# A change to a kernel

A Trainium2 kernel in raw Bass. Each change is traced through the code before it is run; then its result is given, and at the end why.

## The inputs

From the reference program:

~~~python
D_MODEL = 1024
BATCH = 1
SEQ = 256
DEPTH = 2
N_A_LAYERS = DEPTH // 2
N_B_LAYERS = DEPTH - N_A_LAYERS
D_FF = 4 * D_MODEL
NORM_EPS = 1e-6
CHUNK = 128
SGU_WIDTH = D_MODEL
SGU_GROUPS = 8
SGU_GROUP_DIM = SGU_WIDTH // SGU_GROUPS
N_HEADS = 16
N_KV_HEADS = 4
HEADS_PER_GROUP = N_HEADS // N_KV_HEADS
HEAD_DIM = D_MODEL // N_HEADS
CMP_BLOCK = 32
CMP_STRIDE = 16
CMP_HIDDEN = 4 * HEAD_DIM
SEL_BLOCK = 64
N_SELECT = 16
WINDOW = 512
Q_BLOCK = 16
N_BRANCH = 3
FORCE_SCORE = 1e4
DEPTH_2 = 1
GRID_W = 64
CTX_LEN = 256
D_MIX = D_MODEL
GLA_WIDTH = D_MIX // 2
GLA_HEADS = 4
GLA_DV = GLA_WIDTH // GLA_HEADS
GLA_DK = GLA_DV // 2
GLA_QK = GLA_HEADS * GLA_DK
GLA_LOWRANK = 16
GLA_TAU = 16.0
GLA_CHUNK = 64
SC_WIDTH = D_MIX - GLA_WIDTH
D_FF_2 = 2816
EPS = 1e-6
COL_K = 0
COL_V = COL_K + GLA_QK
COL_AF = COL_V + GLA_WIDTH
COL_AB = COL_AF + GLA_LOWRANK
COL_Q = COL_AB + GLA_LOWRANK
COL_OG = COL_Q + GLA_QK
COL_SB = COL_OG + GLA_WIDTH
COL_SC = COL_SB + SC_WIDTH
def setup_inputs(seed=0):
    out = dict(first_inputs(seed))
    for name, value in second_inputs(seed + 1).items():
        if name != "x":
            out[name + "_2"] = value
    return out
def setup_inputs(seed=0):
    import zlib
    import numpy as np
    out = dict(_drawn_inputs(seed))
    spreads = {}
    factors = {'a_ln_b': 3.484,
     'cmp_b1': 5.343,
     'cmp_b2': 3.077,
     'ctx_2': 3.372,
     'b_ada_2': 4.681,
     'g_post_mix_2': 3.356,
     'g_post_ffn_2': 3.361,
     'b_af_2': 5.338,
     'b_ab_2': 5.387,
     'g_head_2': 8.0,
     'b_sc_2': 32.502,
     'b_cf_2': 8.0}
    for name, (base, spread) in spreads.items():
        noise = np.random.default_rng([zlib.crc32(name.encode()), seed]).standard_normal(out[name].shape)
        drawn = base * np.exp(spread * noise) if base else spread * noise
        out[name] = jnp.asarray(drawn.astype(out[name].dtype))
    for name, factor in factors.items():
        out[name] = (out[name] * factor).astype(out[name].dtype)
    return out
~~~

## The kernel

This version passes the check below. Parts that the changes do not touch are left out, as marked.

~~~python
import concourse.bass as bass
from concourse import mybir
F32 = mybir.dt.float32
F32R = mybir.dt.float32r
BF16 = mybir.dt.bfloat16
I8 = mybir.dt.int8
ALU = mybir.AluOpType
ACT = mybir.ActivationFunctionType
AX = mybir.AxisListType
P = 128
T = 256
D = 1024
# ... lines 13 to 50 left out
    def last_use(self, bank, before=None):
# ... lines 52 to 57 left out
def build(nc, I, out, upto="ffn2"):
# ... lines 59 to 65 left out
    S0, G0A, S0B, S1, G0B, SKV, G1A, S1B, G1B, S2, G2A, S2B, G2B = range(13)
    CTX = 13
    GATES = (G0A, G0B, G1A, G1B, G2A, G2B)
    CHUNKS = [4 if b in GATES else 8 for b in range(13)]
    FIRST = [sum(CHUNKS[:b]) for b in range(14)]
    PE_BATCHES = (S0, G0A, S0B, S2, G2B)
# ... lines 72 to 91 left out
    if has("gmlp"):
        M_V, M_U, M_AO = [], [], []
        for j in range(12):
# ... lines 95 to 101 left out
            else:
                M_AO.append(pl.m(rows(I["a_w_out"][0], 2 * (j - 8)), 0))
    M_FF = {}
# ... lines 105 to 108 left out
    def ffn_loads(f):
        pl.restart()
        win, wout = I["ff_w_in"][f], I["ff_w_out"][f]
        M_FF[f] = pl.m(cols(win, 0))
# ... lines 113 to 120 left out
    if has("attn"):
# ... lines 122 to 126 left out
        for n, (src, mids, width) in enumerate([(kv_cols(j), 1, CH) for j in (4, 3, 5)] + q_cols[0:1] +
# ... lines 128 to 135 left out
        M_BO = [pl.m(rows(I["b_w_out"][0], 2 * j), 0) for j in range(4)]
    if has("ffn1"):
        ffn_loads(1)
    if has("gla"):
# ... lines 140 to 149 left out
        WO_ORDER = (2, 3, 0, 1)
        M_WO = [pl.m(rows(I["w_out_2"][0], 2 * j), 0) for j in WO_ORDER]
# ... lines 152 to 165 left out
    at = [16512]
# ... lines 167 to 297 left out
    alx = r("alx", [33, T])
    alc = r("alc", [33, T])
# ... lines 300 to 337 left out
    def sem(name):
        if name not in sems:
            sems[name] = nc.alloc_semaphore(name)
        return sems[name]
    raw_full = [sem(f"raw_full{i}") for i in range(RAW)]
    s_hi, s_lo, s_mm = sem("hi_ready"), sem("lo_ready"), sem("chunk_multiplied")
# ... lines 344 to 356 left out
    COEFS = {S0: (A_N0, C_NORM[0][0]), G0A: (G_N1, C_NORM[0][1]), S0B: (A_N2, C_NORM[0][2]), G0B: (G_N3, C_NORM[0][3]),
             S1: (A_N4, C_NORM[1][0]), SKV: (A_KV, C_KVN), G1A: (G_N5, C_NORM[1][1]), S1B: (A_N6, C_NORM[1][2]),
             G1B: (G_N7, C_NORM[1][3]), S2: (A_N8, C_PREMIX), CTX: (A_N9, C_PREMIX), G2A: (G_N10, C_POSTMIX),
             S2B: (A_N11, C_PREFFN), G2B: (G_N12, C_POSTFFN)}
# ... lines 361 to 367 left out
    s_sqx, s_xd, s_xT = sem("x_squares"), sem("norm_diagonal"), sem("x_normed_and_transposed")
    s_t, s_hh, s_h = sem("modulated"), sem("h_hi_ready"), sem("h_ready")
    s_diag, s_gmm, s_gain = sem("gain_diagonal"), sem("gain_rows_multiplied"), sem("gain_rows_ready")
    s_v, s_root = sem("half_of_the_squares"), sem("roots_ready")
    s_lv, s_lr, s_vn = sem("v_variance_ready"), sem("v_rsqrt_guess"), sem("v_normed")
    s_wsT, s_wTc, s_wT = sem("ws_transposed"), sem("ws_copied"), sem("ws_masked")
    s_mix, s_oa = sem("mixed"), sem("gmlp_out_split")
    s_fsq, s_fh, s_fact = sem("ffn_squared"), sem("ffn_hi"), sem("ffn_act_ready")
    s_out = sem("out_stored")
    s_ht, s_htT = sem("cmp_hidden_rows"), sem("cmp_hidden_transposed")
    s_bsh = [sem("k_cmp_shifted"), sem("v_cmp_shifted")]
    s_kcp, s_asm, s_aw = sem("keys_doubled"), sem("attention_masks_ready"), sem("cmp_weights_loaded")
    s_blk, s_hid, s_w2, s_kv = sem("cmp_blocks_split"), sem("cmp_hidden"), sem("cmp_second"), sem("keys_values_ready")
    s_gtT, s_gexp = sem("gates_turned"), sem("gates_exponentials")
    s_S, s_Sev, s_cx, s_nb, s_exp = (sem("scores"), sem("scores_evacuated"), sem("cmp_scores_shifted"), sem("max_ready"),
                                     sem("exp_done"))
    s_T, s_Tev, s_O = sem("probs_transposed"), sem("probs_copied"), sem("heads_done")
    s_om, s_osum, s_oT, s_oev, s_oh = (sem("heads_scaled"), sem("branches_summed"), sem("pairs_transposed"),
                                       sem("pairs_evacuated"), sem("pairs_split"))
# ... lines 387 to 392 stand in the diff
    s_B, s_qe, s_qi = sem("decays_cumulated"), sem("state_decays"), sem("q_for_states")
    s_D, s_Ex, s_E, s_lev, s_A = (sem("level_differences"), sem("level_decays"), sem("level_operands"),
                                  sem("level_multiplied"), sem("attention_filled"))
    s_cm, s_cvh, s_cv, s_msr = sem("conv_multiplied"), sem("conv_high_ready"), sem("conv_split"), sem("gla_mean_squares_read")
    s_l4, s_r4 = sem("gla_mean_squares_logged"), sem("gla_rsqrt_guess")
    s_o4, s_o2, s_ms4, s_gs = sem("gla_heads_done"), sem("gla_squares"), sem("gla_mean_squares"), sem("gla_out_split")
    s_ue, s_tap, s_sil, s_fa, s_chi, s_cact = (sem("conv_input_ready"), sem("taps_added"), sem("conv_silu"),
                                               sem("conv_gated"), sem("conv_hi"), sem("conv_act_ready"))
    d_ch, a_ch, g_ch = sem("vector_chain"), sem("scalar_chain"), sem("gpsimd_chain")
    U_GMLP, U_FF0, U_ATT, U_FF1, U_GLA, U_FF2 = range(6)
    N_UPD = [0, 1, 2, 3, 4, 5, 6][stage_n]
    GAIN_BANKS = {U_GMLP: (5, 6), U_FF0: (6, 4), U_ATT: (6, 6), U_FF1: (6, 4), U_GLA: (4, 5), U_FF2: (7, 5)}
    NPAIR = NH // 2
    PART = {(0, 0): 0, (0, 1): P, (1, 0): 2 * P, (1, 1): 4 * P}
    def part(qt, br):
        return slice(PART[qt, br], PART[qt, br] + P * (qt + 1))
    def score_psum(hp, qt, br):
        c0 = [P * qt, (NCP + P) * qt + NCP][br == 0]
        return ps[2 * hp + br][:, c0:c0 + P * (qt + 1)]
# ... lines 412 to 431 left out
    with block:
# ... lines 433 to 469 left out
        def _(act):
# ... lines 471 to 502 left out
            def hi(m):
                full(act, pl.nm[m])
                if m >= SPL:
                    act.wait_ge(s_mm, m - SPL + 1)
                w = pl.width[m]
                act.activation(whi[:, m % SPL, 0:w], raw[:, pl.nm[m] % RAW, 0:w], ACT.Copy).then_inc(s_hi, 1)
            def splits(upto_m):
                while split_next[0] < min(upto_m, NM):
                    hi(split_next[0])
                    split_next[0] += 1
            def ada_row(b):
                ada_rows_ready(act, b)
                if b:
                    act.wait_ge(s_col, b)
                act.activation(stage[:, :], ps[ADA_BANK][:, :], ACT.Copy).then_inc(s_row, 1)
# ... lines 518 to 530 left out
            def y_squares(u, m, tt):
                for i in (2 * tt, 2 * tt + 1):
                    if i < 3:
                        act.wait_ge(s_yb, 3 * u + i + 1)
                    else:
                        act.wait_ge(s_mm, m + 1)
# ... lines 537 to 574 left out
            ada_row(S0)
            modulate(0, A_N0, S0, (s_xT, 0))
            splits(2)
            if has("gmlp"):
                for j in range(4):
                    m = M_V[j]
                    act.wait_ge(s_mm, m + 1)
                    act.activation(v_tm[:, :, 256 * j:256 * j + 256], ps[pl.bank[pl.um[m]]][:, :].rearrange("p (t n) -> p t n", t=2),
                                   ACT.Gelu_apprx_tanh).then_inc(s_mid, 1)
                    splits(m + 4)
                for j in range(4):
                    m = M_U[j]
                    if j == 1:
                        ada_row(G0A)
                    act.wait_ge(s_mm, m + 1)
                    act.activation(u_fm[:, 2 * j:2 * j + 2, :], ps[pl.bank[pl.um[m]]][:, :].rearrange("p (k t) -> p k t", t=T),
                                   ACT.Gelu_apprx_tanh).then_inc(s_mid, 1)
                    splits(min(m + 4, M_AO[0] + 1))
                    if j == 0:
# ... lines 594 to 603 stand in the diff
            def ffn(f, u):
                m0, c0 = M_FF[f], 16 * f
                u0 = pl.um[m0]
                def epi(c):
                    m = m0 + (2 * c - 1 if c else 0)
                    act.wait_ge(s_mm, m + 1)
                    if c0 + c > 0:
                        act.wait_ge(s_fh, c0 + c)
                        act.wait_ge(s_fsq, c0 + c)
                    act.activation(fr[:, :], ps[pl.bank[u0 + c]][:, :], ACT.Relu).then_inc(s_mid, 1)
                    act.wait_ge(s_mid, u0 + c + 1)
                    if c0 + c > 0:
                        act.wait_ge(s_fact, c0 + c)
                    act.activation(fm[:, :], fr[:, :], ACT.Square).then_inc(s_fsq, 1)
                for c in range(16):
                    epi(c)
                    if c >= 14:
                        gain_row(u, c - 14)
                    splits(m0 + min(2 * c + 4, 33))
                    if ends_at(f, c - 1) is not None:
                        ada_row(ends_at(f, c - 1))
# ... lines 625 to 646 left out
            if has("ffn0"):
                modulate(1, A_N2, S0B, (s_xT, 4))
                splits(M_FF[0] + 3)
                ffn(0, U_FF0)
            if has("attn"):
# ... lines 652 to 656 left out
                def evac(m, dst, view):
                    act.wait_ge(s_mm, m + 1)
# ... lines 659 to 661 left out
                for j, (m, fm_) in enumerate(((M_KC, kc_fm), (M_VC, vc_fm))):
# ... lines 663 to 684 left out
                for j in range(2):
                    act.wait_ge(s_mm, M_CW[j][1] + 1)
# ... lines 687 to 695 left out
                splits(M_BO[0] + 1)
# ... lines 697 to 699 left out
                splits(M_BO[1] + 1)
# ... lines 701 to 731 left out
                for p in range(NPAIR):
# ... lines 733 to 740 left out
                    if p == NPAIR - 2:
                        splits(M_BO[2] + 1)
                splits(M_BO[3] + 1)
# ... lines 744 to 746 left out
                ada_row(S1B)
                gain_row(U_ATT, 0)
                splits(M_BO[3] + 2)
                gain_row(U_ATT, 1)
                end_of_stage(U_ATT, M_BO[3])
            if has("ffn1"):
                modulate(4, A_N6, S1B, (s_xT, 12))
                splits(M_FF[1] + 3)
                ffn(1, U_FF1)
            if has("gla"):
# ... lines 757 to 760 left out
                def evac2(m, which, dst, func=ACT.Copy, scale=1.0, view=two):
                    if which == 0:
                        act.wait_ge(s_mm, m + 1)
# ... lines 764 to 771 left out
                evac2(M_AL, 0, alx[0:32, :], view=lambda b: b[0:32, 0:T])
                evac2(M_AL, 1, alc[0:32, :], view=lambda b: b[0:32, 0:T])
# ... lines 774 to 808 left out
                for n, (m, dst) in enumerate(((M_SX[1], ct[:, 2:4, :]), (M_SB[0], sbt[:, 0:2, :]), (M_SB[1], sbt[:, 2:4, :]))):
                    evac2(m, 0, dst)
                    splits(m + 4)
                    decays(2 * n + 2)
                    decays(2 * n + 3)
                evac2(M_OG[0], 0, og[:, 0:2, :], func=ACT.Silu)
                splits(M_OG[0] + 4)
                act.wait_ge(s_cm, 1)
                act.activation(cvh, sct[:, :, :], ACT.Copy).then_inc(s_cvh, 1)
                evac2(M_OG[1], 0, og[:, 2:4, :], func=ACT.Silu)
                splits(M_WO[0] + 3)
                act.wait_ge(s_o4, 1)
                for b in range(2):
                    ins = act.activation(o2[:, 2 * b:2 * b + 2, :], two(ps[O_BANKS[b]]), ACT.Square)
                ins.then_inc(s_o2, 1)
                act.wait_ge(s_ms4, 1)
                for b in range(2):
                    act.activation(n4[:, 2 * b:2 * b + 2, :], two(ps[MS_BANKS[b]]), ACT.Ln, bias=eps[:, 0:1], scale=D / P)\
                       .then_inc(s_l4, 1)
                act.wait_ge(s_l4, 2)
# ... lines 829 to 840 stand in the diff
                    if c:
                        act.wait_ge(s_tap, 8 * c)
                        act.wait_ge(s_sil, c)
                    bank = ps[6 + c % 2]
                    act.activation(ut[:, :, :], bank[:, :].rearrange("p (k t) -> p k t", t=T), ACT.Copy)
                    for k in range(2):
                        b_, w_ = C_BCF + 2 * c + k, C_WCF + 22 * 4 + 2 * c + k
                        ins = act.activation(cvt[:, k, :], bank[:, T * k:T * k + T], ACT.Identity,
                                             bias=vec[:, b_:b_ + 1], scale=vec[:, w_:w_ + 1])
                    ins.then_inc(s_ue, 1)
                    splits((M_GA[c + 1] if c + 1 < CF else M_DN[c]) + 1)
                    act.wait_ge(s_tap, 8 * c + 8)
                    if c:
                        act.wait_ge(s_fa, c)
                    act.activation(sl[:, :, :], cvt[:, :, :], ACT.Silu).then_inc(s_sil, 1)
                    splits(M_DN[c] + 1)
                    act.wait_ge(s_fa, c + 1)
                    act.activation(chi[:, c % 2, :], fa[:, :, :].rearrange("p k t -> p (k t)"), ACT.Copy).then_inc(s_chi, 1)
                for c in range(CF):
# ... lines 860 to 866 left out
        def _(dve):
# ... lines 868 to 909 left out
            def splits(upto_m):
                while split_next[0] < min(upto_m, NM):
                    n = next_load[0]
                    if pl.kind[n] == "M":
                        lo(pl.order[n])
                        split_next[0] += 1
                    elif not on_pe(pl.ab[pl.order[n]]):
                        mac(pl.order[n])
                    next_load[0] += 1
# ... lines 919 to 944 left out
            def update_x(u, e=None, between=None):
                def times_gain(i):
                    dve.wait_ge(s_sqy, 4 * u + i + 1)
                    if i < 2:
                        dve.wait_ge(s_gain, 2 * u + i + 1)
                    n = slice(512 * (i % 2), 512 * (i % 2) + 512)
                    dve.tensor_tensor(yg[:, i // 2, n], ps[i][:, :], gain[:, n], ALU.mult).then_inc(s_yg, 1)
                def half_of_y(tt):
                    dve.wait_ge(s_sqy, 4 * u + 2 * tt + 1)
                    first_half(ssy, tt)
                def norm_of_y(tt):
                    dve.wait_ge(s_sqy, 4 * u + 2 * tt + 2)
                    r, q = rsqrt(ssy, tt)
                    link(dve.tensor_tensor(rsy[:, tt:tt + 1], r, q, ALU.mult))
                def add(i):
                    dve.wait_ge(s_yg, 4 * u + i + 1)
                    tt, n = i // 2, slice(512 * (i % 2), 512 * (i % 2) + 512)
                    dve.scalar_tensor_tensor(out=x[:, tt, n], in0=yg[:, tt, n], scalar=rsy[:, tt:tt + 1], in1=x[:, tt, n],
                                             op0=ALU.mult, op1=ALU.add).then_inc(s_x, 1)
                for tt in range(2):
                    half_of_y(tt)
                    times_gain(2 * tt)
                    times_gain(2 * tt + 1)
                    norm_of_y(tt)
                    add(2 * tt)
                    add(2 * tt + 1)
                    if e is not None:
                        half_of_x(e, tt)
                        norm_tile(e, tt)
                    if not tt and between is not None:
                        mods(between)
# ... lines 976 to 997 left out
            def mods(b):
                dve.wait_ge(s_col, b + 1)
                n = 8 if b in GATES else 16
                grid = lambda a: a.rearrange("p (g n) -> p g n", n=4)
                bias = grid(vec[:, BIAS[b]:BIAS[b] + n])
                if b == S2:
                    dve.tensor_tensor(grid(mod[:, CTX, 0:n]), ada_sums(b, 1), bias, ALU.add)
                dve.tensor_tensor(grid(mod[:, b, 0:n]), ada_sums(b), bias, ALU.add).then_inc(s_read, 1)
                dve.wait_ge(s_read, b + 1)
                if b == S2:
                    coefs(CTX)
                coefs(b).then_inc(s_mod, 1)
                dve.wait_ge(s_mod, b + 1)
# ... lines 1011 to 1032 left out
            mods(S0)
# ... lines 1034 to 1038 left out
            if has("gmlp"):
# ... lines 1040 to 1055 left out
                mods(G0A)
# ... lines 1057 to 1066 left out
                splits(M_AO[0] + 1)
                dve.wait_ge(s_h, 8)
                dve.wait_ge(s_mid, pl.um[M_U[3]] + 1)
                dve.wait_ge(s_mm, M_U[3] + 1)
# ... lines 1071 to 1080 left out
                splits(M_AO[3] + 2)
                if not has("ffn0"):
                    update_x(U_GMLP)
            def ffn(f, u, gain_of):
                m0, c0 = M_FF[f], 16 * f
                mid0 = pl.um[m0]
                def epi(c):
                    dve.wait_ge(s_mid, mid0 + c + 1)
                    if c >= 3:
                        dve.wait_ge(s_mm, m0 + 2 * (c - 3) + 3)
# ... lines 1091 to 1094 left out
                for c in range(16):
                    epi(c)
                    splits(m0 + min(2 * c + 4, 33))
                    if ends_at(f, c - 2) is not None:
                        mods(ends_at(f, c - 2))
# ... lines 1100 to 1115 left out
            if has("ffn0"):
                update_x(U_GMLP, 1, S0B)
                split_h(1, hh, hl)
                splits(M_FF[0] + 3)
                ffn(0, U_FF0, G_N3)
            if has("attn"):
                update_x(U_FF0, 2, G1A)
# ... lines 1123 to 1126 left out
                def compress(j):
                    dve.wait_ge(s_bsh[j], 64)
                    if j:
                        dve.wait_ge(s_mm, M_VW + 1)
# ... lines 1131 to 1154 left out
                splits(M_BO[0] + 1)
# ... lines 1156 to 1204 left out
                dve.wait_ge(s_gexp, 1)
                link(dve.tensor_scalar(gate[:, :, :], gate[:, :, :], 1.0, None, ALU.add))
                link(dve.reciprocal(gate[:, :, :], gate[:, :, :]))
                g_ = gate[:, :, :].rearrange("p t (h n) -> p t h n", n=3)[:, :, :, 0]
                link(dve.tensor_tensor(g_, g_, cm01[:, :, 0:1].broadcast_to([P, 2, NH]), ALU.mult))
                splits(M_BO[1] + 1)
                for p in range(NPAIR):
                    if p:
                        gated(p - 1)
                        branches(p - 1)
                    if p + 1 < NPAIR:
                        scores_out(2 * p + 2)
                        scores_out(2 * p + 3)
                    if p >= 2:
                        low(p - 2)
                splits(M_BO[2] + 1)
                gated(NPAIR - 1)
                branches(NPAIR - 1)
                dve.wait_ge(s_osum, NPAIR)
# ... lines 1224 to 1234 stand in the diff
            if has("gla"):
                update_x(U_FF1, 4, S2B)
                split_h(5, hh, hl)
                dve.wait_ge(s_cT, 4)
                split_h(6, gh, gl)
                splits(M_Q2 + 4)
                lt = [wc[:, 0, :], wc[:, 1, :], bx[:, 0:2, :].rearrange("p k t -> p (k t)"),
                      bx[:, 2:4, :].rearrange("p k t -> p (k t)")]
                gt = [gc[:, 0, :], gc[:, 1, :], gx[:, 0:2, :].rearrange("p k t -> p (k t)"),
                      gx[:, 2:4, :].rearrange("p k t -> p (k t)")]
                for b in range(4):
                    dve.wait_ge(s_la, b + 1)
                    dve.scalar_tensor_tensor(out=gt[b], in0=ps[b][:, :], scalar=0.0, in1=lt[b], op0=ALU.min, op1=ALU.subtract)\
                       .then_inc(s_g, 1)
                splits(M_SC[0] + 4)
                dve.wait_ge(s_g, 4)
                link(dve.memset(bx[:, 2:4, 0:1], 0.0))
                for j in range(4):
                    n = T if j < 2 else T - 1
# ... lines 1254 to 1279 left out
                tap = lambda w, k: vec[:, C_WSC + 4 * w + k:C_WSC + 4 * w + k + 1]
                def conv(step):
                    if step == 0:
                        for j in range(2):
                            dve.wait_ge(s_mid, pl.um[M_SX[j]] + 1)
                            ins = dve.tensor_tensor(ct[:, 2 * j:2 * j + 2, :], ct[:, 2 * j:2 * j + 2, :], sct[:, 2 * j:2 * j + 2, :],
                                                    ALU.mult)
                        link(ins)
                        for k in range(4):
                            ins = dve.tensor_scalar(sct[:, k, :], ct[:, k, :], tap(1, k), vec[:, C_BSC + k:C_BSC + k + 1],
                                                    ALU.mult, ALU.add)
                        link(ins)
                    elif step < 3:
                        w, to, frm = ((0, slice(1, 64), slice(0, 63)), (2, slice(0, 63), slice(1, 64)))[step - 1]
                        for k in range(4):
                            ins = dve.scalar_tensor_tensor(out=row(sct, k)[:, :, to], in0=row(ct, k)[:, :, frm], scalar=tap(w, k),
                                                           in1=row(sct, k)[:, :, to], op0=ALU.mult, op1=ALU.add)
                        link(ins)
                    else:
# ... lines 1299 to 1305 stand in the diff
                for n in range(3):
                    fill(2 * n + 1)
                    fill(2 * n + 2)
                    conv(n)
                    operands(2 * n + 2)
                    operands(2 * n + 3)
                    if n == 1:
                        dve.wait_ge(s_qe, 1)
                        q_ = qk[:, 0:2, :].rearrange("p (a k) t -> p a k t", a=1).broadcast_to([P, 2, 2, T])
                        qi_ = qi[:, :, :].rearrange("p (a k) t -> p a k t", a=2)
                        dve.tensor_tensor(qi_, qi_, q_, ALU.mult).then_inc(s_qi, 1)
                    splits((M_SX[1], M_SB[0], M_SB[1])[n] + 4)
                conv(3)
                fill(7)
                fill(8)
                dve.wait_ge(s_cvh, 1)
                dve.tensor_tensor(cvl, sct[:, :, :], cvh, ALU.subtract).then_inc(s_cv, 1)
                splits(M_WO[0] + 3)
                for b in range(2):
                    q = slice(2 * b, 2 * b + 2)
                    dve.wait_ge(s_l4, b + 1)
                    dve.tensor_scalar(v4[:, q, :], ps[MS_BANKS[b]][:, :].rearrange("p (k t) -> p k t", k=2), D / P, EPS, ALU.mult, ALU.add)\
                       .then_inc(s_msr, 1)
                    dve.wait_ge(s_msr, b + 1)
# ... lines 1330 to 1341 left out
                splits(M_WO[3] + 2)
            if has("ffn2"):
                update_x(U_GLA, 5)
                split_h(7, hh, hl)
                splits(M_UP[0] + 3)
                mods(G2B)
                TAPS = [(dr, dc) for dr in (-1, 0, 1) for dc in (-1, 0, 1) if (dr, dc) != (0, 0)]
                HROW, WROW = T // 64, 64
                def conv_epi(c):
                    dve.wait_ge(s_ue, c + 1)
                    for n, (dr, dc) in enumerate(TAPS):
# ... lines 1353 to 1366 left out
                    dve.wait_ge(s_mm, M_GA[c] + 1)
# ... lines 1368 to 1381 left out
                update_x(U_FF2)
        @block.tensor
        def _(pe):
# ... lines 1385 to 1399 left out
            def ada_chunks(n):
                for a in range(chunks[0], chunks[0] + n):
                    if on_pe(pl.ab[a]):
                        ada_chunk(a)
                chunks[0] += n
# ... lines 1405 to 1412 left out
            def ada_cols(b):
                pe.wait_ge(s_row, b + 1)
                sel, w = (sel4[:, :], 8) if b not in GATES else (sel2[:, :] if on_pe(b) else sel4[:, 0:4:2], 2)
                for n in range(4):
                    mm = pe.matmul(ps[ADA_BANK][:, w * n:w * n + w], stage[:, P * n:P * n + P], sel, start=True, stop=True)
                mm.then_inc(s_col, 1)
            def gain_row(u, half):
                pe.wait_ge(s_diag, u + 1)
                if half and GAIN_BANKS[u][0] == GAIN_BANKS[u][1]:
                    pe.wait_ge(s_gain, 2 * u + 1)
                pe.matmul(ps[GAIN_BANKS[u][half]][:, :], one1[:, 0:P], tmp[:, half, :], start=True, stop=True).then_inc(s_gmm, 1)
            def keep_warm(n, bank):
                for _ in range(n):
                    pe.matmul(ps[bank][:, :], zb[:, 0:P], zb[:, :], start=True, stop=True)
            def x_transposes(e, tt):
                pe.wait_ge(s_xd, 2 * e + tt + 1)
                for kt in range(KT):
                    c0 = T * (kt % 2) + P * tt
                    mm = pe.matmul(ps[X_BANKS[kt // 2]][:, c0:c0 + P], x[:, tt, kt * P:kt * P + P], xd[:, tt, :],
# ... lines 1432 to 1441 stand in the diff
                    for tt in range(2):
                        c0 = T * (kt % 2) + P * tt
                        mm = pe.transpose(ps[CTX_BANKS[b]][:, c0:c0 + P], ctx_tm[:, tt, kt * P:kt * P + P], ident[:, :])
                mm.then_inc(s_cT, 1)
            def w_of(m, kts=KT):
                w = pl.width[m] // kts
                v = slice(0, pl.width[m])
                return (whi[:, m % SPL, v].rearrange("p (k n) -> p k n", n=w),
                        wlo[:, m % SPL, v].rearrange("p (k n) -> p k n", n=w))
            def feature_major(m, bank, ah, al):
                wh, wl = w_of(m)
                for nt in range(wh.shape[2] // P):
                    dst = bank[:, T * nt:T * nt + T]
                    n = slice(nt * P, nt * P + P)
                    for kt in range(KT):
                        pe.matmul(dst, wh[:, kt, n], ah[:, kt, :], start=kt == 0, stop=False)
                        pe.matmul(dst, wh[:, kt, n], al[:, kt, :], start=False, stop=False)
                        mm = pe.matmul(dst, wl[:, kt, n], ah[:, kt, :], start=False, stop=kt == KT - 1)
                return mm
# ... lines 1461 to 1494 left out
            def linear_mid(m, ah, al, tm=False, o=None):
# ... lines 1496 to 1505 left out
                mm.then_inc(s_mm, 1)
            def tile_onto_y(m, ah, al, t, first=False):
                wh, wl = w_of(m, 2)
                s, n = slice(P * t, P * t + P), [slice(0, 512), slice(512, 1024)]
                for k in range(2):
                    a, b = ah(k, s), al(k, s)
                    for i, (st_, w) in enumerate(((a, wh), (a, wl), (b, wh))):
# ... lines 1513 to 1527 left out
            def rows_onto_y(m, ah, al, first=False):
# ... lines 1529 to 1531 left out
                mm.then_inc(s_mm, 1)
            def last_rows_onto_y(m, ah, al):
# ... lines 1534 to 1536 left out
                mm.then_inc(s_mm, 1)
            def end_of_y(m, r0, r1, between, then):
                split_ready(m)
                tile_onto_y(m, *r0, 0)
                between()
                split_ready(m + 1)
                last_tile_onto_y(m + 1, *r1, 0)
                then()
                tile_onto_y(m, *r0, 1).then_inc(s_mm, 1)
                last_tile_onto_y(m + 1, *r1, 1).then_inc(s_mm, 1)
            def h_rows(k0):
                return (lambda k, s: hh[:, k0 + k, s]), (lambda k, s: hl[:, k0 + k, s])
            def ffn(f, o, u):
                m0, c0 = M_FF[f], 16 * f
# ... lines 1551 to 1557 left out
                boundary(2 * f + 1)
                ff_in(0, o=o)
                for c in range(15):
# ... lines 1561 to 1568 left out
                    if c < 14:
                        rows_onto_y(m0 + 2 * c + 2, *squares(c), first=c == 0)
                        ada_chunks(FF_ADA[f][c])
                        if ends_at(f, c - 1) is not None:
                            ada_cols(ends_at(f, c - 1))
# ... lines 1574 to 1578 left out
                end_of_y(m0 + 30, r14, (at_(fhi), at_(flo)), squares_ready, lambda: ada_cols(ends_at(f, 14)))
                ada_chunks(FF_ADA[f][14])
# ... lines 1581 to 1591 left out
            ada_chunks(2)
            pe.wait_ge(s_crow, 16 * 4)
            vectors(0)
            ada_chunks(2)
            x_transposes(0, 0)
            x_transposes(0, 1)
            ada_chunks(2)
            keep_warm(WARM_START, 6)
            ada_chunks(1)
# ... lines 1601 to 1603 left out
            ada_chunks(1)
            keep_warm(WARM_START, 6)
            ada_cols(S0)
            if has("gmlp"):
                for j in range(4):
                    if j >= 2:
                        ada_chunks(1)
# ... lines 1611 to 1620 left out
                for j in range(4):
                    if j < 2:
                        ada_chunks(1)
                    linear_mid(M_U[j], hh, hl)
                    if j == 2:
                        ada_cols(G0A)
# ... lines 1627 to 1632 left out
                ada_chunks(2)
# ... lines 1634 to 1639 left out
                ada_chunks(2)
                for j in range(3):
# ... lines 1642 to 1644 left out
                    if j < 2:
                        rows_onto_y(M_AO[j], *h_rows(2 * j), first=j == 0)
                        ada_chunks(2)
                    if j == 2:
                        gain_row(U_GMLP, 0)
                        gain_row(U_GMLP, 1)
                        end_of_y(M_AO[2], h_rows(4), h_rows(6), lambda: pe.wait_ge(s_oa, 4), lambda: ada_cols(S0B))
# ... lines 1652 to 1654 left out
            if has("attn"):
                boundary(2)
# ... lines 1657 to 1665 left out
                for j in range(2):
                    pe.wait_ge(s_blk, j + 1)
                    for c in range(2):
# ... lines 1669 to 1677 left out
                        mm.then_inc(s_mm, 1)
# ... lines 1679 to 1693 left out
                mm.then_inc(s_mm, 1)
# ... lines 1695 to 1770 left out
                for p in range(NPAIR):
# ... lines 1772 to 1776 left out
                    else:
                        pe.wait_ge(s_Sev, NH)
                        rows_onto_y(M_BO[0], *h_rows(0), first=True)
                    turn(2 * p + 1)
                    if p == 0:
                        pe.wait_ge(s_mid, pl.um[M_Q[3]] + 1)
                        ada_bank_free(S1B)
# ... lines 1784 to 1792 left out
                rows_onto_y(M_BO[1], *h_rows(2))
                last_pair(NPAIR - 1)
                ada_sum(S1B)
                gain_row(U_ATT, 0)
                def last_heads():
                    gain_row(U_ATT, 1)
                    pe.wait_ge(s_oh, NPAIR)
                end_of_y(M_BO[2], h_rows(4), h_rows(6), last_heads, lambda: ada_cols(S1B))
            if has("ffn1"):
                ffn(1, 4, U_FF1)
            if has("gla"):
                boundary(4)
                pe.wait_ge(s_cn, 2)
                pe.wait_ge(s_x, 4 * U_FF1 + 4)
                ada_bank_free(G2B)
                for b in range(3):
                    ctx_transposes(b)
                def linear_two(m, tm):
                    split_ready(m)
                    for i, (ah, al_, t_) in enumerate(((hh, hl, tm[0]), (gh, gl, tm[1]))):
                        u = pl.um[m] + i
                        mid_free(u)
                        bank = ps[pl.bank[u]]
                        if m == M_K2:
                            if i:
                                pe.wait_ge(s_t, 8 * 5 + 6)
                                ctx_transposes(3)
                            mm = first_product(m, bank, ah, al_, 5 + i, t_)
                        elif t_:
                            mm = token_major(m, bank, ah, al_)
                        else:
                            mm = feature_major(m, bank, ah, al_)
                    mm.then_inc(s_mm, 1)
                linear_two(M_K2, (False, True))
                for j in range(2):
                    linear_two(M_V2[j], (True, True))
                linear_two(M_AL, (False, False))
# ... lines 1830 to 1836 stand in the diff
                    mm = pe.matmul(ps[2 + j // 2][:, T * (j % 2):T * (j % 2) + T], wab[:, P * j:P * j + P], alx[:, :], start=True, stop=True)
# ... lines 1838 to 1844 stand in the diff
                pe.matmul(ps[0][:, 0:T], ones, gc[:, 1, 0:T], start=False, stop=True)
                pe.matmul(ps[1][:, 0:T], trif[:, :], gc[:, 1, 0:T], start=True, stop=True)
                pe.matmul(ps[0][:, T:512], trib[:, :], gc[:, 0, T:512], start=True, stop=True)
                pe.matmul(ps[1][:, T:512], trib[:, :], gc[:, 1, T:512], start=True, stop=False)
                pe.matmul(ps[1][:, T:512], ones, gc[:, 0, T:512], start=False, stop=True).then_inc(s_cum, 1)
                linear_mid(M_SX[0], hh, hl)
                pe.wait_ge(s_kd, 1)
                pe.wait_ge(s_g, 4)
                for f in range(2):
                    for h in range(GHD):
                        dst = ps[2][64 * (h % 2):64 * (h % 2) + 64, 256 * f + P * (h // 2):256 * f + P * (h // 2) + P]
                        for tt in range(2):
                            mm = pe.matmul(dst, wc[:, tt, 256 * f + 64 * h:256 * f + 64 * h + 64], vctx[:, tt, P * h:P * h + P],
                                           start=tt == 0, stop=tt == 1)
                mm.then_inc(s_st, 1)
                def level(n):
                    if n == 0:
                        op = qk[:, :, :]
                    else:
# ... lines 1864 to 1878 left out
                for n, m in enumerate((M_SX[1], *M_SB, M_OG[0])):
# ... lines 1880 to 1882 left out
                linear_mid(M_OG[1], hh, hl)
                pe.wait_ge(s_qi, 1)
                pe.wait_ge(s_A, 9)
                pe.wait_ge(s_mid, pl.um[M_OG[0]] + 1)
                for h in range(GHD):
                    b = slice(64 * (h % 2), 64 * (h % 2) + 64)
                    o = ps[O_BANKS[h % 2]][:, T * (h // 2):T * (h // 2) + T]
                    for f in range(2):
                        pe.matmul(o, st[b, f, h // 2, :], qi[b, 2 * f + h // 2, :], start=f == 0, stop=False)
                    for it in range(2):
                        for jt in range(2):
                            a_ = (a_d if it == jt else a_x)[:, h % 2, jt, h // 2, :]
                            mm = pe.matmul(o[:, P * it:P * it + P], vx[:, jt, P * h:P * h + P], a_, start=False, stop=it + jt == 2)
                mm.then_inc(s_o4, 1)
                pe.wait_ge(s_o2, 1)
                pe.wait_ge(s_mid, pl.um[M_OG[1]] + 1)
                for b in range(2):
                    mm = pe.matmul(ps[MS_BANKS[b]][:, :], onesm[:, :], o2[:, 2 * b:2 * b + 2, :].rearrange("p k t -> p (k t)"), start=True, stop=True)
                mm.then_inc(s_ms4, 1)
# ... lines 1902 to 1917 stand in the diff
                        feature_major(m, ps[bank], hh, hl).then_inc(s_mm, 1)
                    else:
                        first_product(m, ps[bank], hh, hl, o).then_inc(s_mm, 1)
                def down(c):
                    pe.wait_ge(s_cact, c + 1)
                    at_ = lambda b: (lambda k, s: b[:, c % 2, T * k + s.start:T * k + s.stop])
                    if c < CF - 1:
                        rows_onto_y(M_DN[c], at_(chi), at_(clo), first=c == 0)
# ... lines 1926 to 1931 stand in the diff
                        if c:
                            pe.wait_ge(s_ue, c)
                        else:
                            ada_bank_free(G2B + 1)
                        up(M_UP[c + 1], 6 + (c + 1) % 2)
                        if c:
                            pe.wait_ge(s_fa, c)
                        up(M_GA[c + 1], 4 + (c + 1) % 2)
                    else:
                        pe.wait_ge(s_ue, c)
                        pe.wait_ge(s_fa, c)
                        gain_row(U_FF2, 0)
                        gain_row(U_FF2, 1)
                    down(c)
        @block.gpsimd
        def _(pool):
            chain = [0]
            def link(ins):
                ins.then_inc(g_ch, 1)
# ... lines 1951 to 1959 left out
            pool.memset(cpad[:, :, :, :], 0.0).then_inc(s_cpad0, 1)
            link(pool.memset(one32[:, :], 0.0))
            pool.memset(one32[:, 0:1], 1.0).then_inc(s_cpad0, 1)
            if has("gmlp"):
                pool.wait_ge(s_wTc, 2)
                pool.affine_select(out=wT[:, :, :], in_=wT[:, :, :], compare_op=ALU.is_ge, fill=0.0, base=0,
                                   pattern=[[0, 8], [1, P]], channel_multiplier=-1).then_inc(s_wT, 1)
            if has("attn"):
                pool.wait_ge(s_mm, M_FF[0] + 32)
                for v in (v_s[:, :, :, HD:HD1], v_w[:, :, :, HD:HD1], vcs[:, :, HD:HD1]):
                    pool.memset(v, 1.0).then_inc(s_one, 1)
                link(pool.memset(cmask[:, :], 0.0))
                pool.affine_select(out=cmask[:, :], in_=cmask[:, :], compare_op=ALU.is_ge, fill=NEG, base=P,
                                   pattern=[[-1, T]], channel_multiplier=1).then_inc(s_asm, 1)
                for m_, keep, fill in ((cmm, 0.0, NEG), (cm01, 1.0, 0.0)):
                    link(pool.memset(m_[:, :, :], keep))
                    pool.affine_select(out=m_[:, :, :], in_=m_[:, :, :], compare_op=ALU.is_ge, fill=fill, base=-31,
                                       pattern=[[P, 2], [-16, NCP]], channel_multiplier=1).then_inc(s_asm, 1)
            if has("gla"):
# ... lines 1979 to 1988 stand in the diff
                                       pattern=[[-cm, P]], channel_multiplier=cm).then_inc(s_gm3, 1)
                link(pool.memset(lmask[:, :, :], 1.0))
                for n in range(7):
                    s = 64 >> n
                    v = lmask[:, n, :].rearrange("p (b a e) -> p b a e", a=2, e=s)
                    link(pool.affine_select(out=v, in_=v, compare_op=ALU.is_ge, fill=0.0, base=-s,
                                            pattern=[[-2 * s, P // (2 * s)], [s, 2], [0, s]], channel_multiplier=1))
                    ins = pool.affine_select(out=v, in_=v, compare_op=ALU.is_ge, fill=0.0, base=2 * s - 1,
# ... lines 1997 to 2003 stand in the diff
                    if l >= 2:
                        pool.wait_ge(s_lev, l)
                    blocks = lambda a: a.rearrange("p k (b e) -> p k b e", e=2 * s)
                    fw, bw_ = blocks(bx[:, 0:2, :]), blocks(bx[:, 2:4, :])
                    eq, ek = blocks(eb[:, l % 2, 0:2, :]), blocks(eb[:, l % 2, 2:4, :])
                    shape = [P, 2, T // (2 * s), s]
                    fm_, bm = fw[:, :, :, s - 1:s].broadcast_to(shape), bw_[:, :, :, s:s + 1].broadcast_to(shape)
                    left, right = slice(0, s), slice(s, 2 * s)
                    pool.tensor_tensor(eq[:, :, :, right], fw[:, :, :, right], fm_, ALU.subtract)
                    pool.tensor_tensor(ek[:, :, :, left], fm_, fw[:, :, :, left], ALU.subtract)
                    pool.tensor_tensor(eq[:, :, :, left], bm, bw_[:, :, :, left], ALU.subtract)
                    pool.tensor_tensor(ek[:, :, :, right], bw_[:, :, :, right], bm, ALU.subtract).then_inc(s_D, 1)
_INS = ["x", "c", "ada_w", "ada_b", "norm_g", "a_w_in", "a_ln_g", "a_ln_b", "a_w_s", "a_b_s", "a_w_out", "kv_ada_w",
        "kv_ada_b", "kv_norm_g", "kv_w", "cmp_pos", "cmp_w1", "cmp_b1", "cmp_w2", "cmp_b2", "b_w_in", "b_w_out",
        "ff_w_in", "ff_w_out", "c_2", "ctx_2", "c_ctx_2", "w_ada_2", "b_ada_2", "g_pre_mix_2", "g_post_mix_2",
        "g_pre_ffn_2", "g_post_ffn_2", "w_in_2", "w_af_2", "b_af_2", "w_ab_2", "b_ab_2", "g_head_2", "w_sc_2",
        "b_sc_2", "w_out_2", "w_up_2", "w_cf_2", "b_cf_2", "w_down_2"]
_OUTS = [((1, 256, 1024), "float32")]
# ... lines 2022 to 2037 left out
~~~

## The check

Each version is built for the chip and then run in the instruction-level simulator with its race detector on. The run must end, and the outputs must be finite and agree with the reference within bounds. A version can fail by a data race, a semaphore race, a deadlock, NaN or inf, wrong values, a read of memory that it has not written, or a refusal by the build. The simulator fills memory that was never written with NaN and refuses most reads of bytes that still belong to an earlier tile. The race detector takes semaphore waits and drains, with what follows from them, as order. Queue order serves between TensorE's matmuls and transposes, except in the row-tile case below; on another engine it does not order a compute instruction's write after an earlier compute instruction's read, whatever the distance. It also counts as data races, when nothing orders them, two engines on one PSUM bank and 32-partition quadrant, reads included; two matmuls from different row tiles of one tiling mode into one bank and quadrant; and two Pool instructions in which different Q7 cores both read or both write the same 16 partitions, the cores being counted from each operand's start partition. A wait on an engine's compute instruction covers its earlier compute instructions. Most reads of SBUF or PSUM bytes last written under another tensor's name are refused, padding included.

## Change 1, to the kernel above

~~~diff
--- before.py
+++ after.py
@@ -387,6 +387,7 @@
     s_pcm, s_one = sem("cmp_weights_zeroed"), sem("ones_beside_values")
     s_ctx, s_sqc, s_cn, s_cT = sem("ctx_loaded"), sem("ctx_squares"), sem("ctx_normed"), sem("ctx_transposed")
     s_wz, s_wab, s_gm3 = sem("gate_weights_zeroed"), sem("gate_weights_loaded"), sem("gla_masks_ready")
+    s_al1 = sem("ones_below_low_ranks")
     s_gp, s_la, s_g = sem("gates_multiplied"), sem("gates_logged"), sem("log_decays_ready")
     s_cum, s_wc, s_kd, s_st, s_ste = (sem("decays_summed"), sem("decays_to_end"), sem("ctx_keys_decayed"),
                                       sem("states_multiplied"), sem("states_ready"))
@@ -594,10 +595,9 @@
                         act.wait_ge(s_lv, 1)
                         act.activation(lr[:, 1, :], lr[:, 0, :], ACT.Sqrt).then_inc(s_lr, 1)
                 use_roots()
-                splits(M_AO[3])
+                splits(M_AO[3] + 1)
                 gain_row(U_GMLP, 0)
                 gain_row(U_GMLP, 1)
-                splits(M_AO[3] + 1)
                 ada_row(S0B)
                 splits(M_AO[3] + 2)
                 end_of_stage(U_GMLP, M_AO[3])
@@ -829,12 +829,12 @@
                 act.activation(r4[:, :, :], n4[:, :, :], ACT.Exp, scale=-0.5).then_inc(s_r4, 1)
                 use_roots()
                 splits(M_WO[3] + 2)
-                ada_row(G2B)
                 gain_row(U_GLA, 0)
                 gain_row(U_GLA, 1)
                 end_of_stage(U_GLA, M_WO[3])
             if has("ffn2"):
                 modulate(7, A_N11, S2B, (s_xT, 20))
+                ada_row(G2B)
                 splits(M_UP[0] + 3)
                 def conv_epi(c):
                     act.wait_ge(s_mm, M_UP[c] + 1)
@@ -1224,11 +1224,9 @@
                 gain_diag(U_ATT, G_N5)
                 low(NPAIR - 2)
                 low(NPAIR - 1)
-                splits(M_BO[3] + 1)
-                mods(S1B)
                 splits(M_BO[3] + 2)
             if has("ffn1"):
-                update_x(U_ATT, 3)
+                update_x(U_ATT, 3, S1B)
                 split_h(4, hh, hl)
                 splits(M_FF[1] + 3)
                 ffn(1, U_FF1, G_N7)
@@ -1299,7 +1297,7 @@
                         dve.wait_ge(s_mid, pl.um[M_SB[1]] + 1)
                         dve.tensor_tensor(sct[:, :, :], sct[:, :, :], sbt[:, :, :], ALU.mult).then_inc(s_cm, 1)
                 operands(0)
-                dve.wait_ge(s_gm3, 9)
+                dve.wait_ge(s_gm3, 3)
                 fill(0)
                 operands(1)
                 splits(M_SX[0] + 4)
@@ -1432,10 +1430,12 @@
                                    start=True, stop=True)
                     if tt and kt % 2:
                         mm.then_inc(s_xT, 1)
-            def boundary(e):
-                x_transposes(e, 0)
+            def dummies(e):
                 pe.wait_ge(s_gain, 2 * e)
                 keep_warm(WARM_BOUNDARY, 6)
+            def boundary(e, meanwhile=dummies):
+                x_transposes(e, 0)
+                meanwhile(e)
                 x_transposes(e, 1)
             def ctx_transposes(b):
                 for kt in (2 * b, 2 * b + 1):
@@ -1830,7 +1830,7 @@
                 linear_mid(M_Q2, hh, hl)
                 pe.wait_ge(s_mid, pl.um[M_AL] + 2)
                 pe.wait_ge(s_wab, 64)
-                pe.wait_ge(s_gm3, 2)
+                pe.wait_ge(s_al1, 2)
                 for tt in range(2):
                     pe.matmul(ps[tt][:, :], alc[:, P * tt:P * tt + P], wab[:, :], start=True, stop=True)
                 for j in range(4):
@@ -1838,7 +1838,7 @@
                 mm.then_inc(s_gp, 1)
                 for j in range(2):
                     linear_mid(M_SC[j], hh, hl)
-                pe.wait_ge(s_gm3, 4)
+                pe.wait_ge(s_gm3, 2)
                 pe.wait_ge(s_g, 2)
                 ones = one1[:, 0:P]
                 pe.matmul(ps[0][:, 0:T], trif[:, :], gc[:, 0, 0:T], start=True, stop=False)
@@ -1902,16 +1902,17 @@
                 pe.wait_ge(s_cv, 1)
                 for j in range(2):
                     rows_onto_y(M_WO[j], (lambda k, s, j=j: cvh[:, 2 * j + k, s]), (lambda k, s, j=j: cvl[:, 2 * j + k, s]), first=j == 0)
-                pe.wait_ge(s_l4, 2)
-                pe.wait_ge(s_msr, 2)
-                ada_chunks(4)
                 pe.wait_ge(s_gs, 1)
                 def gains():
                     gain_row(U_GLA, 0)
                     gain_row(U_GLA, 1)
-                end_of_y(M_WO[2], h_rows(2 * WO_ORDER[2]), h_rows(2 * WO_ORDER[3]), gains, lambda: ada_cols(G2B))
+                end_of_y(M_WO[2], h_rows(2 * WO_ORDER[2]), h_rows(2 * WO_ORDER[3]), gains, lambda: None)
             if has("ffn2"):
-                boundary(5)
+                def last_modulation(e):
+                    pe.wait_ge(s_l4, 2)
+                    pe.wait_ge(s_msr, 2)
+                    ada_chunks(4)
+                boundary(5, last_modulation)
                 def up(m, bank, o=None):
                     split_ready(m)
                     if o is None:
@@ -1926,6 +1927,7 @@
                     else:
                         last_rows_onto_y(M_DN[c], at_(chi), at_(clo))
                 up(M_UP[0], 6, o=7)
+                ada_cols(G2B)
                 up(M_GA[0], 4)
                 for c in range(CF):
                     if c + 1 < CF:
@@ -1979,10 +1981,6 @@
                 pool.wait_ge(s_mm, M_FF[1] + 1)
                 pool.memset(wab[:, :], 0.0).then_inc(s_wz, 1)
                 pool.wait_ge(s_wz, 1)
-                pool.wait_ge(s_mm, M_FF[1] + 32)
-                for n, a in enumerate((alx, alc)):
-                    pool.memset(a[32:33, :], 1.0).then_inc(s_gm3, 1)
-                    pool.wait_ge(s_gm3, n + 1)
                 for tri, cm in ((trif, 1), (trib, -1)):
                     link(pool.memset(tri[:, :], 1.0))
                     pool.affine_select(out=tri[:, :], in_=tri[:, :], compare_op=ALU.is_ge, fill=0.0, base=-1,
@@ -1997,7 +1995,12 @@
                                              pattern=[[2 * s, P // (2 * s)], [-s, 2], [0, s]], channel_multiplier=-1)
                     if n < 6:
                         link(ins)
-                ins.then_inc(s_gm3, 5)
+                ins.then_inc(s_gm3, 1)
+                pool.wait_ge(s_mm, M_FF[1] + 32)
+                pool.wait_ge(s_gm3, 3)
+                for n, a in enumerate((alx, alc)):
+                    pool.memset(a[32:33, :], 1.0).then_inc(s_al1, 1)
+                    pool.wait_ge(s_al1, n + 1)
                 pool.wait_ge(s_B, 1)
                 for l in range(8):
                     s = 128 >> l
~~~

### Trace

1. Hunks in order.
- A semaphore `s_al1` is added.
- ACT, gMLP end: `splits(M_AO[3] + 1)` moves ahead of both `gain_row`s.
- ACT, GLA end: `ada_row(G2B)` moves behind `modulate(7, ...)`; it touches `stage` and `ADA_BANK`.
- DVE, attention end: `splits(M_BO[3] + 1)` and `mods(S1B)` go; `update_x(U_ATT, 3, S1B)` runs the mods between the tiles.
- DVE waits `s_gm3` for 3, not 9.
- PE: `boundary` takes a `meanwhile`; its default is the former dummies.
- PE: the gate matmuls wait `s_al1` 2; the cumulating ones wait `s_gm3` 2.
- PE: the `s_l4`/`s_msr` waits and `ada_chunks(4)` move into `boundary(5)`; `ada_cols(G2B)` goes behind `up(M_UP[0], 6, o=7)`.
- Pool: the ones in `alx`/`alc` move behind `lmask`; `lmask` increments by 1.

2. Do the `s_gm3` counts still add up? Pool increments once for `trif`, once for `trib`, once for the last `lmask` select: 1, 2, 3. PE needs both triangles: 2. DVE needs `lmask`: 3. Can the third increment stand in for the second? The `link(pool.memset(lmask...))` and the linked selects lie between, all on Pool, and a wait on one covers the earlier ones, so the last select starts after both triangles. The counts have one meaning each.

3. `s_al1`: the memsets of `alx[32:33, :]` and `alc[32:33, :]` raise it to 1 and 2, with a wait after each. PE waits for 2 before reading `alc` and `alx` with `wab`. ACT writes rows 0 to 31 only (`alx[0:32, :]`), and PE waits `s_mid` at `pl.um[M_AL] + 2` for those. Every row has a writer before the read.

4. Pool neighbours: a memset starting at partition 32 puts core 0 on partitions that core 2 serves in a full-height instruction. Does it meet the last `lmask` select? `pool.wait_ge(s_gm3, 3)` stands between. After `alc`, the wait for `s_al1` 2 precedes the level subtractions. The Trainium skill's GPSIMD page says consecutive Pool instructions are no barrier between cores; here a semaphore closes each pair.

5. Are triangles and `lmask` now written too early? Formerly they followed `s_mm` at `M_FF[1] + 32`; now only `M_FF[1] + 1`. If they lie over an FFN buffer, this is a race. The layout lines (167 to 297) are left out. `wab` was already written at that earlier point, and the diff keeps the late wait just for `alx`/`alc`, whose `r(...)` lines print no addresses. At `M_FF[1] + 1` the attention stage has ended, since the first FFN product needs h built from its result. Nothing printed shows an overlap; this remains open as a risk.

6. Can Pool hang? It waits `M_FF[1] + 32`, whose matmul needs nothing from the GLA masks, then its own `s_gm3`. PE's wait for `s_al1` comes in GLA, after that. No cycle.

7. gMLP splits: `hi(M_AO[3])` waits `s_mm` at `M_AO[3] - SPL + 1`. With SPL as low as 2 that is `M_AO[1]` done. PE runs `rows_onto_y(M_AO[1])` before `gain_row(U_GMLP, 0)`, without needing ACT's gain copies for it. No cycle with any SPL of 2 or more.

8. S1B on DVE: `gain_diag` and both `low`s precede `splits(M_BO[3] + 2)`. For SPL 2 its last `lo` needs `M_BO[2]` done; PE gets there through `last_heads` (gain rows, `s_oh`) and `ada_cols(S1B)`, which needs ACT's `ada_row(S1B)`, not DVE's mods. Then `update_x` runs tile 0, and `mods(S1B)` waits `s_col` 8, given by `ada_cols(S1B)` inside `end_of_y`. The mods order stays 6, then 7. ACT's `modulate(4, A_N6, S1B, ...)` comes later than both. DVE's macs for S1B lie in the earlier splits.

9. Does the late read of `ADA_BANK` meet PE in `boundary(3)`? `update_x(U_GMLP, 1, S0B)` reads that bank in the same place, beside the same function's transposes and bank 6 dummies. Those transposes would overwrite its sums were a bank shared, so neither is `ADA_BANK`. `ada_bank_free(G2B + 1)` before `up(M_UP[1], 7)` points to bank 7.

10. GLA end: do `gains` now write banks 4 and 5 before the waits on `s_l4` and `s_msr`? PE still waits `s_gs` 1. DVE reaches the output split after waiting `s_l4` 1 and 2 and `s_msr` 1 and 2 (its increment is among lines left out), so `s_gs` would imply both. `ada_chunks(4)`, which may land on a mean-squares bank, keeps its own explicit waits.

11. `boundary(5)` loses `s_gain` 10. Are the gain rows in 4 and 5 overwritten early? `x_transposes(5, 0)` waits `s_xd` 11; DVE gives that after `times_gain(0)` and `(1)`, which wait `s_gain` 9 and 10. The gains have been copied by then. The chunks stand between the two transposes on another bank, so the transposed halves survive.

12. G2B chain: PE chunks; `x_transposes(5, 1)`; ACT `modulate(7)`; `ada_row(G2B)`, needing the chunks and `s_col` 12; PE `up(M_UP[0])`, whose halves came from `splits(M_WO[3] + 2)`; `ada_cols(G2B)`, needing `s_row` 13; DVE `splits(M_UP[0] + 3)`, needing at most `M_UP[0]` done for SPL 2; `mods(G2B)`, needing `s_col` 13. ACT's split for `M_UP[1]` follows `ada_row`, and PE asks for it after `ada_cols`. The chain runs one way. Before `up(M_UP[1], 7)` the bank is freed by `ada_bank_free`.

13. Raw slots: the four chunks are now consumed after `M_WO[2]`, `M_WO[3]` and ACT's split of `M_UP[0]`. If their loads lie ahead of these and RAW is small, the load of `M_UP[0]` waits for a slot held by a chunk, ACT's `splits(M_WO[3] + 2)` waits for that load, `end_of_stage` and `s_xd` wait for ACT, and PE never reaches the chunks. Between `M_WO[1]` and `M_WO[2]` that would need seven slots. RAW and the load plan are left out, so no hang can be shown.

14. Weighing: semaphore counts, bank reuse and stage chains close on printed lines. Two risks rest on unseen lines: the raw ring (hang), ranked first because it would be certain if present, and the earlier mask writes (race). The riskiest new access is `ada_chunks(4)` between the transposes, closed by its `s_l4` and `s_msr` waits. The forecast is a pass with moderate confidence.

Verdict before the run: it passes the check (chance of passing: 66 in 100).

### Result

The version passed the check. It also gave the right result on a Trainium2 chip.

## Why change 1 passed

A near version failed with a data race:

~~~text
RaceCondition: Serialization hazard (Pool instruction with Q7 core 2 writing SBUF partitions 32-47 then Pool instruction with Q7 core 0 writing SBUF partitions 32-47): the earlier instruction is Pool instruction #44 and engine Pool is only synchronized with Pool instructions through #43 when the current instruction issues; two Q7 cores both reading, or both writing, the same 16 SBUF partitions at the same time can corrupt data and hang the Pool engine (seen on trn2 hardware). Make the Pool engine wait for the earlier instruction's completion before it issues the current one.
Earlier instruction:
[cut]
~~~

From that version to this one:

~~~diff
--- before.py
+++ after.py
@@ -1998,6 +1998,8 @@
                 ins.then_inc(s_gm3, 1)
                 pool.wait_ge(s_mm, M_FF[1] + 32)
-                for a in (alx, alc):
+                pool.wait_ge(s_gm3, 3)
+                for n, a in enumerate((alx, alc)):
                     pool.memset(a[32:33, :], 1.0).then_inc(s_al1, 1)
+                    pool.wait_ge(s_al1, n + 1)
                 pool.wait_ge(s_B, 1)
                 for l in range(8):
~~~

The weakest place is the Pool queue around the moved ones. The last `lmask` select is not linked (`if n < 6:`) and covers all partitions. `pool.memset(a[32:33, :], 1.0)` follows, starting at partition 32, so its core 0 writes partitions 32-47, which core 2 writes in the select. `pool.wait_ge(s_gm3, 3)` holds the first memset until that select's increment; `pool.wait_ge(s_al1, n + 1)` holds what follows each memset.

The near version lacks these waits. Its message has core 2, then core 0, writing 32-47, with Pool synchronized only through #43 when #44 is the earlier instruction. It names no operands; #44 is likely the unlinked select and the later one the `alx` memset. The missing `s_al1` waits would also leave `alc` open against the full-height subtractions unless `s_B` covers it; no run shows that.

In the kernel before the change the memsets followed `pool.wait_ge(s_wz, 1)` and each had its own `s_gm3` wait.

The rule comes from the message and the check: two cores writing the same 16 partitions, counted from each operand's start, need a completion wait or an explicit drain between them. The Trainium skill's GPSIMD page agrees that consecutive Pool instructions are no barrier.

The trace in hindsight. The forecast was right. Step 4 decided it: it counted the cores from the start partition and closed the pair with `pool.wait_ge(s_gm3, 3)`, and the near run confirms that this pair is the danger.

Step 14 ranked the raw ring first among the risks and called `ada_chunks(4)` the riskiest new access, where the near run points to step 4's memsets. Step 5 rested on the left-out layout, step 13 on the left-out `RAW` and load plan, step 9 on inference about `ADA_BANK`, and step 10 partly on the unseen `s_gs` increment. The pass, with the chip's right result, shows no hang from the raw ring and no race reported from the earlier mask writes.

To carry over. When a Pool memset that starts at partition 32 is moved next to a full-height Pool instruction, count the Q7 cores from each operand's start and look for a completion wait on both sides of it.
